# A change to a kernel

A Trainium2 kernel in raw Bass. Each change is traced through the code before it is run; then its result is given, and at the end why.

## The inputs

From the reference program:

~~~python
D_MODEL = 1024
BATCH = 1
SEQ = 256
DEPTH = 2
PLE_DIM = 256
N_HEADS = 16
HEAD_DIM = 64
ATT_DIM = N_HEADS * HEAD_DIM
NSA_KV_HEADS = 4
NSA_KV_DIM = NSA_KV_HEADS * HEAD_DIM
CMP_BLOCK = 32
CMP_STRIDE = 16
CMP_HIDDEN = 256
SEL_BLOCK = 64
SEL_TOPN = 16
WINDOW = 512
NSA_Q_BLOCK = 64
NSA_PROJ = ATT_DIM + 6 * NSA_KV_DIM + 3 * N_HEADS
MOBA_KV_HEADS = 4
MOBA_KV_DIM = MOBA_KV_HEADS * HEAD_DIM
MOBA_BLOCK = 256
MOBA_TOPK = 3
MOBA_Q_BLOCK = 16
N_GROUPS = 4
EXPERTS_PER_GROUP = 8
N_EXPERTS = N_GROUPS * EXPERTS_PER_GROUP
TOPK_IN_GROUP = 2
D_EXPERT = 128
NORM_EPS = 1e-6
FORCED_SCORE = 1e9
DEPTH_2 = 4
N_MIXERS = 3
N_SUB = 3
D_FF = 2816
MACARON_W = 0.5
N_A = (DEPTH_2 + 2) // 3
N_B = (DEPTH_2 + 1) // 3
N_C = DEPTH_2 // 3
N_A_VRES = max(N_A - 1, 0)
RW_HEAD = 64
RW_HEADS = D_MODEL // RW_HEAD
RW_DECAY_LORA = max(32, int(round(1.8 * D_MODEL ** 0.5 / 32)) * 32)
RW_AAA_LORA = max(32, int(round(1.8 * D_MODEL ** 0.5 / 32)) * 32)
RW_GN_EPS = 64e-5
MB_GROUPS = 8
def setup_inputs(seed=0):
    out = dict(first_inputs(seed))
    for name, value in second_inputs(seed + 1).items():
        if name != "x":
            out[name + "_2"] = value
    return out
def setup_inputs(seed=0):
    import zlib
    import numpy as np
    out = dict(_drawn_inputs(seed))
    spreads = {}
    factors = {'a_ck_pos': 3.877,
     'k_norm_shared': 2.956,
     'b_q_norm': 2.739,
     'moe_b_expert': 2.916,
     'rw_w1_2': 8.0,
     'rw_w2_2': 8.0,
     'rw_a0_2': 8.0,
     'rw_k_k_2': 4.356,
     'rw_k_a_2': 4.149,
     'rw_ln_w_2': 7.653,
     'rw_ln_b_2': 8.0,
     'rw_v0_2': 8.0,
     'rw_v1_2': 3.424,
     'rw_v2_2': 3.397,
     'mb_conv_b_2': 8.0,
     'mb_D_2': 5.038,
     'mb_norm_g_2': 5.744,
     'sw_q_norm_2': 8.0,
     'sw_k_norm_2': 8.0,
     'sw_sinks_2': 200.0}
    for name, (base, spread) in spreads.items():
        noise = np.random.default_rng([zlib.crc32(name.encode()), seed]).standard_normal(out[name].shape)
        drawn = base * np.exp(spread * noise) if base else spread * noise
        out[name] = jnp.asarray(drawn.astype(out[name].dtype))
    for name, factor in factors.items():
        out[name] = (out[name] * factor).astype(out[name].dtype)
    return out
~~~

## The kernel

This version passes the check below. Parts that the changes do not touch are left out, as marked.

~~~python
from contextlib import ExitStack
import itertools
import numpy as np
import concourse.bass as bass
import concourse.mybir as mybir
from concourse.alu_op_type import AluOpType as ALU
F32 = mybir.dt.float32
FR = mybir.dt.float32r
I32 = mybir.dt.int32
ACT = mybir.ActivationFunctionType
AX = mybir.AxisListType
T = 256
# ... lines 13 to 16 left out
PIECE = 1024
# ... lines 18 to 25 left out
    cols, at = {}, 0
# ... lines 27 to 82 left out
        at = self.cols
# ... lines 84 to 87 left out
        at = self.size
# ... lines 89 to 93 left out
        for at, rows, cols, fn in self.params:
# ... lines 95 to 98 left out
        for at, rows, cols, fn in self.chunks:
# ... lines 100 to 148 left out
    def up(self, *events, by=1):
        self.count += by
        for event in events:
            self.value[event] = self.count
        return self.sem, by
# ... lines 154 to 159 left out
    def then_inc(self, sem, by):
        return self
class Engine:
    def __init__(self, real, identity):
        self.real, self.identity, self.seen = real, identity, {}
    def wait_ge(self, sem, value):
        if self.real is not None and value > self.seen.get(sem.name, 0):
            self.real.wait_ge(sem, value)
            self.seen[sem.name] = value
# ... lines 169 to 195 left out
    def act(self, out, a, func, bias=0.0, scale=1.0, accum=None):
        if not self.real:
            return Uncounted()
        return self.real.activation(out, a, func, bias=bias, scale=scale, accum_out=accum)
# ... lines 200 to 206 left out
    def tp(self, out, a):
        if not self.real:
            return Uncounted()
        n = a.shape[0]
        base = a.base_partition() if callable(a.base_partition) else a.base_partition
        return self.real.transpose(out, a, self.identity[base:base + n, base:base + n])
# ... lines 213 to 216 left out
        self.at, self.off, self.rows, self.cols, self.dst, self.freed = at, off, rows, cols, dst, []
class Piece:
    def __init__(self, at, raw, hi, lo, chunk, by, old, after):
        self.at, self.raw, self.hi, self.lo, self.chunk = at, raw, hi, lo, chunk
        self.by, self.old, self.after = by, old, after
# ... lines 222 to 231 left out
        self.st, self.name, self.kt, self.groups = st, name, kt, groups
# ... lines 233 to 237 left out
def build_program(nc, stop=None):
# ... lines 239 to 243 left out
    def sb(name, cols, dt=F32, rows=128):
        return ctx.enter_context(nc.sbuf_tensor(name, [rows, cols], dt))
# ... lines 246 to 249 left out
    product, scored, turned, summed, small = (signal(n) for n in ("product", "scored", "turned", "summed", "small"))
    w_hi, x_hi, a_out, a_step = (signal(n) for n in ("w_hi", "x_hi", "a_out", "a_step"))
    w_lo_v, x_lo, v_out, x_new, v_ada, v_step = (
        signal(n) for n in ("w_lo_v", "x_lo", "v_out", "x_new", "v_ada", "v_step"))
# ... lines 254 to 257 left out
    hT = sb("hT", 2048)
# ... lines 259 to 277 left out
    with ExitStack() as other:
        def sc(name, cols, dt):
            return other.enter_context(nc.sbuf_tensor(name, [128, cols], dt))
# ... lines 281 to 284 left out
    with ExitStack() as other:
        other.enter_context(nc.sbuf_tensor("below_hz", [128, 4096], F32))
        hz = other.enter_context(nc.sbuf_tensor("hz", [128, 4096], FR))
        ha = other.enter_context(nc.sbuf_tensor("ha", [128, 4096], FR))
    pb = [ctx.enter_context(nc.psum_tensor(f"pb{i}", [128, 512], F32)) for i in range(8)]
# ... lines 290 to 297 left out
    X3, H3, Q3 = (v3(t, 0, 8, T) for t in (xT, hT, sq))
# ... lines 299 to 315 left out
    class Banks:
# ... lines 317 to 320 left out
        def take(self, e, key, *freed):
            i = self.ids[self.at % len(self.ids)]
            self.at += 1
            return self.hold(e, i, key, *freed)
        def hold(self, e, i, key, *freed):
            for sig, event in self.free[i]:
                e.wait_ge(*sig[event])
            self.free[i], where[key] = freed, i
            return pb[i]
    bk = Banks()
    def bank(*key):
        return pb[where.get(key, 0)]
# ... lines 333 to 335 left out
        at = len(chunks)
# ... lines 337 to 345 left out
    def piece(raw, c, slot, by, after):
        at = npieces[0]
# ... lines 348 to 351 left out
        hi, lo = (wp[:, (2 * slot + j) * PIECE:(2 * slot + j) * PIECE + n] for j in range(2))
        if len(raw.shape) == 3:
            hi, lo = (a.rearrange("p (k n) -> p k n", k=raw.shape[1]) for a in (hi, lo))
        p = Piece(at, raw, hi, lo, c, by, slot_user.get(slot), after)
# ... lines 356 to 423 left out
    def split_hi(e, pieces):
        for p in pieces:
            if p.after is not None:
                e.wait_ge(*p.after[0][p.after[1]])
            if p.old is not None:
                e.wait_ge(*product["used", p.old.at])
            e.wait_ge(*landed(p.chunk))
            e.act(p.hi, p.raw, ACT.Copy).then_inc(*w_hi.up(("piece", p.at)))
    def split_lo_v(e, pieces):
        for p in pieces:
            if "v" in p.by:
                e.wait_ge(*w_hi["piece", p.at])
                e.tt(p.share(p.lo, "v"), p.share(p.raw, "v"), p.share(p.hi, "v"), ALU.subtract).then_inc(
                    *w_lo_v.up(("piece", p.at)))
    def split_lo_g(e, pieces):
        for p in pieces:
            if "g" in p.by:
                e.wait_ge(*w_hi["piece", p.at])
                e.tt(p.share(p.lo, "g"), p.share(p.raw, "g"), p.share(p.hi, "g"), ALU.subtract).then_inc(
# ... lines 443 to 449 left out
    def mm3(e, out, w, x, start, stop):
        e.mm(out, w[0], x[0], start, False, skip=True)
        e.mm(out, w[0], x[1], False, False, skip=True)
        return e.mm(out, w[1], x[0], False, stop, skip=True)
# ... lines 454 to 457 left out
    def lin_pe(e, lin, x, ready, freed, behind=lambda m: None, ahead=0):
        for g in lin.groups:
            for n, m in enumerate(g.ms):
# ... lines 461 to 465 left out
                for part, p in enumerate(g.pieces):
                    split_ready(e, p)
                    for k in range(kk):
                        c = part * kk + k
                        sig, event = ready(c)
                        e.wait_ge(*sig[event])
                        ins = mm3(e, ps[:, 0:T], [a[:, k, n * 128:(n + 1) * 128] for a in (p.hi, p.lo)], x(c),
                                  c == 0, c == lin.kt - 1)
                    over = [("used", p.at)] if n == len(g.ms) - 1 else []
                    ins.then_inc(*product.up(*over, *([key] if part == len(g.pieces) - 1 else [])))
            for m in g.ms:
                behind(m)
    def squares_dve(e, lin, dst, at=0):
# ... lines 479 to 483 left out
    def squares_act(e, lin, dst, sq3, at=0):
# ... lines 485 to 501 left out
    def residual_dve(e, lin):
        for g in lin.groups:
            split_lo_v(e, g.due if g is not lin.groups[-1] else early(lin.st + 1))
            for m in g.ms:
                e.wait_ge(*product[lin.st, lin.name, m])
                e.tt(X3[:, m, :], X3[:, m, :], bank(lin.st, lin.name, m)[:, 0:T], ALU.add).then_inc(
                    *x_new.up((lin.st, m), (lin.st, lin.name, m)))
    def gated_dve(e, lin, l):
        for g in lin.groups:
            split_lo_v(e, g.due if g is not lin.groups[-1] else early(lin.st + 1))
            for m in g.ms:
                e.wait_ge(*product[lin.st, lin.name, m])
                e.stt(X3[:, m, :], bank(lin.st, lin.name, m)[:, 0:T], mod(l, 1, 2, m), X3[:, m, :], ALU.mult,
                      ALU.add).then_inc(*x_new.up((lin.st, m), (lin.st, lin.name, m)))
# ... lines 516 to 540 left out
    def norm_act(e, st):
        e.tables("natural_log_exp_and_others")
        for k in range(KD):
            e.wait_ge(*x_new[st - 1, k])
# ... lines 545 to 550 left out
        ps = bk.take(e, (st, "mean"), (a_out, (st, "minus half")))
# ... lines 552 to 575 left out
    def scaled_dve(e, st, tag, lo, gain):
        e.wait_ge(*v_step[st, "scale"])
        for k in range(KD + 1):
# ... lines 579 to 583 left out
            if k > 0:
                e.wait_ge(*x_hi[st, tag, k - 1])
                e.tt(lo[:, k - 1, :], H3[:, k - 1, :], hi_of(lo)[:, k - 1, :], ALU.subtract).then_inc(
                    *x_lo.up((st, tag, k - 1)))
    def scaled_act(e, st, tag, hi):
        for k in range(KD):
            e.wait_ge(*v_step[st, tag, "h", k])
            e.act(hi[:, k, :], H3[:, k, :], ACT.Copy).then_inc(*x_hi.up((st, tag, k)))
    def hi_of(lo):
        return {id(Hl): Hh, id(Zl): Zh}[id(lo)]
# ... lines 594 to 640 left out
        s.st = st
# ... lines 642 to 644 left out
    def plan_glu(st, units, first, unit, slot0, after, skip=()):
        g = Stage()
        g.st, g.units, g.first, g.pieces, g.split, g.rest, g.ada = st, units, first, [], [], [], {}
# ... lines 648 to 674 left out
                fetch()
            if u > 0 and u >= first and (u % 2 == 0 or u == first + 2 > 2):
                g.ada[u] = plan_ada()
            if first == u > 0:
                fetch()
        assert len(g.pieces) == units
        return g
    sg = [sq[:, 768 + i * 256:768 + (i + 1) * 256] for i in range(3)]
    eh = [ex[:, i * 512:i * 512 + 256] for i in range(3)]
# ... lines 684 to 689 stand in the diff
        def products(u):
            key = (st, "glu", u)
            ps = bk.take(e, key, (v_out, key))
            if u == 0:
                pair = g.pieces[u][0:2]
                for p in pair:
                    split_ready(e, p)
                for k in range(KD):
                    for sig, event in ready(k):
                        e.wait_ge(*sig[event])
                    for b, p in enumerate(pair):
                        ins = mm3(e, ps[:, b * T:(b + 1) * T], part((p.hi, p.lo), k * 128), in_hx(k), k == 0 == b,
                                  k == KD - 1)
                ins.then_inc(*product.up(("used", pair[0].at), ("used", pair[1].at), key))
                return
            for b, p in enumerate(g.pieces[u][0:2]):
                split_ready(e, p)
                for k in range(KD):
                    for sig, event in ready(k):
                        e.wait_ge(*sig[event])
                    ins = mm3(e, ps[:, b * T:(b + 1) * T], part((p.hi, p.lo), k * 128), in_hx(k), k == 0, k == KD - 1)
                ins.then_inc(*product.up(("used", p.at), *([key] if b else [])))
                if b == 0 and u in middle:
                    middle[u]()
        def spread(u):
            key = (st, "cw", u)
            ps = bk.take(e, key, (v_out, key))
            e.wait_ge(*x_lo[st, "cwT"])
            e.mm(ps[:, 0:T], both_rows[:, u:u + 1].to_broadcast([128, 128]), cw, True, True).then_inc(*summed.up(key))
        def down(u):
# ... lines 720 to 733 stand in the diff
                hooks[u]()
            if u == g.first > 0:
                for n in range(u):
                    spread(n)
                for n in range(u):
                    down(n)
                spread(u)
            elif u >= g.first:
                if cw is not None:
                    spread(u)
# ... lines 744 to 749 stand in the diff
        def silu(u):
            if cw:
                e.wait_ge(*v_step[st, "gate", u])
                e.act(sg[u % 3], sg[u % 3], ACT.Silu).then_inc(*a_out.up((st, "silu", u)))
# ... lines 754 to 764 stand in the diff
            if u < len(hooks):
                hooks[u](silu, high)
                continue
            split_hi(e, g.split[u + 1] if u + 1 < g.units else early(st + 1))
            if g.ada.get(u) is not None:
# ... lines 770 to 782 stand in the diff
            e.tt(sg[u % 3], sg[u % 3], bank(st, "glu", u)[:, T:2 * T], ALU.mult).then_inc(*v_out.up((st, "glu", u)))
        def weigh(u):
            e.wait_ge(*v_out[st, "glu", u])
            e.wait_ge(*summed[st, "cw", u])
            e.tt(sg[u % 3], sg[u % 3], bank(st, "cw", u)[:, 0:T], ALU.mult).then_inc(*v_out.up((st, "cw", u)))
        def low(u):
            e.wait_ge(*x_hi[st, "hid", u])
            e.tt(el[u % 3], sg[u % 3], eh[u % 3], ALU.subtract).then_inc(*x_lo.up((st, "hid", u)))
        for u in range(g.units):
            if u < len(hooks):
                hooks[u](gate, up, weigh, low)
                continue
            split_lo_v(e, g.split[u + 1] if u + 1 < g.units else early(st + 1))
            if g.ada.get(u) is not None:
                ada_dve(e, g.ada[u])
            if cw:
                gate(u)
            up(u)
            if cw:
# ... lines 802 to 809 stand in the diff
            if u == g.first:
                e.wait_ge(*x_lo[g.st, "hid", u - 1])
                split_lo_g(e, g.rest)
        split_lo_g(e, early(g.st + 1))
    def head_sums_pe(e, key, base, sq3, n, count, ready):
        ps = bk.take(e, (key, "sum"), (v_step, (key, "sum")))
        for k in range(count):
            sig, event = ready(k)
            e.wait_ge(*sig[event])
            ins = e.mm(ps[base:base + 16, 0:n], half_select(k), sq3[:, k, :], k == 0, k == count - 1)
        ins.then_inc(*summed.up((key, "sum")))
    def head_var_dve(e, key, base, n, mult, add, op1=ALU.add):
        e.wait_ge(*summed[key, "sum"])
        e.wait_ge(*v_step.last)
        ps = bank(key, "sum")[base:base + 16, 0:n]
# ... lines 825 to 829 left out
        ps = bk.take(e, (key, "spread", k), freed)
# ... lines 831 to 850 left out
    def attention_pe(e, st, units, off):
        bk.use([2, 3, 4, 5, 6, 7])
        for i in range(len(units) + 5):
# ... lines 854 to 862 left out
            if 0 <= n < len(units):
                u = units[n]
                hp, m = u.h % 2, u.h // 2
                if u.first and hp == 0:
                    bk.hold(e, m % 2, (st, "o", m), (x_lo, (st, "o", m)))
                o = pb[m % 2][64 * hp:64 * hp + 64, :]
                start = u.first
                if n == 0:
                    repeated_pe(e, pb[m % 2], BEFORE_VALUES)
# ... lines 872 to 882 left out
            if 0 <= n < len(units):
# ... lines 884 to 888 left out
                for j in range(3):
                    ins = e.tp(ps[:, j * 128:(j + 1) * 128], b[:, j * 128:(j + 1) * 128])
                ins.then_inc(*turned.up((st, "p", n)))
# ... lines 892 to 894 left out
    def attention_act(e, st, units, off):
        for i in range(len(units) + 5):
            m = finished(units, i - 5)
            if m is not None:
                e.wait_ge(*product[st, "o", m])
                e.act(Hh[:, m, :], bank(st, "o", m)[:, 0:T], ACT.Copy).then_inc(*x_hi.up((st, "o", m)))
# ... lines 901 to 910 left out
            if 0 <= n < len(units):
                if n >= NB:
                    e.wait_ge(*product[st, "pv", n - NB])
                e.wait_ge(*turned[st, "p", n])
                e.act(att_turned(off, n), bank(st, "p", n)[:, 0:384], ACT.Copy).then_inc(*a_out.up((st, "p", n)))
    def attention_dve(e, st, units, off, bias_ready=None):
        for i in range(len(units) + 5):
# ... lines 918 to 935 left out
            if 0 <= n < len(units):
                u, b, s = units[n], att_scores(off, n), att_stats(off, n)
                if n >= NB:
                    e.wait_ge(*turned[st, "p", n - NB])
# ... lines 940 to 953 left out
    def alibi_pool(e, st, bias):
        e.wait_ge(*x_new[st - 1, 7])
        for h in range(16):
            e.ts(bias[h], C("dist"), -SLOPES[HEADS[h]], None, ALU.mult).then_inc(*g_step.up((st, "bias")))
    def copied_act(e, lin, dst):
        for g in lin.groups:
            split_hi(e, g.due)
            for m in g.ms:
                e.wait_ge(*product[lin.st, lin.name, m])
                e.act(dst[:, m, :], bank(lin.st, lin.name, m)[:, 0:T], ACT.Copy).then_inc(*a_out.up((lin.st, lin.name, m)))
    def nsa(st):
        S = stage(st)
# ... lines 966 to 968 left out
        w = Weights(st, (5, 6, 7), (x_new, (st - 1, 7)), (512, D, dup(1024)), (512, D, dup(1280)), (256, D, cut(1536)),
# ... lines 970 to 998 left out
        units = []
# ... lines 1000 to 1021 left out
        def pe(e):
# ... lines 1023 to 1062 left out
            for qb in range(2):
# ... lines 1064 to 1073 left out
                for h4 in range(4):
                    ps = bk.take(e, (st, "pc", qb, h4), (v_out, (st, "pc", qb, h4)))
                    e.wait_ge(*v_step[st, "cmp", qb])
                    for j in range(4):
                        ins = e.tp(ps[0:15, j * 128:(j + 1) * 128], c3[:, h4 * 4 + j, :])
                    ins.then_inc(*turned.up((st, "pc", qb, h4)))
            attention_pe(e, st, units, a_off)
            lin_pe(e, l_out, in_hx, lambda c: (x_lo, (st, "o", c)), x_new, ahead=BEHIND_NORM)
        def dve(e):
# ... lines 1083 to 1085 left out
            for name in ("ck", "cv"):
                pos = pc(f"{name}_pos", 0, 16)
                for grp in l_win[name].groups:
                    split_lo_v(e, grp.due)
                    for m in grp.ms:
                        e.wait_ge(*product[st, name, m])
                        pv = bank(st, name, m)[:, 0:T].rearrange("p (n k two) -> p two k n", k=8, two=2)
                        for hf in range(2):
                            r = slice(64 * hf, 64 * hf + 64)
                            for kh in range(2):
                                ins = e.tt(win[name][r, kh * 8:(kh + 1) * 8, m * 15:(m + 1) * 15], pv[r, hf, :, kh:kh + 15],
# ... lines 1097 to 1116 left out
            for qb in range(2):
# ... lines 1118 to 1141 left out
                for h4 in range(4):
                    e.wait_ge(*turned[st, "pc", qb, h4])
# ... lines 1144 to 1149 left out
        def act(e):
            split_hi(e, w.first)
            norm_act(e, st)
            norm_root_act(e, st)
            scaled_act(e, st, "h", Hh)
            for name in ("ck", "cv"):
                due_hi(e, l_win[name])
            for n in range(2):
                squares_act(e, l_k[n], kT[:, 2 * n:2 * n + 2], ksq[:, 2 * n:2 * n + 2])
            for name in ("ck", "cv"):
                for m in range(2):
                    e.wait_ge(*product[st, name + "1", m])
                    e.act(hid[name][:, m, :], bank(st, name + "1", m)[:, 0:60], ACT.Gelu_apprx_tanh).then_inc(
                        *a_out.up((st, name + "1", m)))
            e.wait_ge(*v_out[st, "kc", 0])
            e.act(csq[:, 0, :], kcT[:, 0, :], ACT.Square).then_inc(*a_step.up((st, "kc", 0)))
            squares_act(e, l_q, qT, Q3)
            tokens_act(e, "gate", gts, 48, ACT.Sigmoid)
            e.tables("natural_log_exp_and_others")
            for qb in range(2):
                e.wait_ge(*v_step[st, "cdiff", qb])
                e.act(cs, cs, ACT.Exp).then_inc(*a_step.up((st, "cexp", qb)))
                tokens_act(e, ("vS", "vW")[qb], (vS, vW)[qb], 256, ACT.Copy)
            attention_act(e, st, units, a_off)
            split_hi(e, w_out.first)
            last_hi(e, l_out)
# ... lines 1176 to 1183 left out
        S.pe, S.dve, S.act, S.pool = pe, dve, act, pool
    def grouped(st, slots_in, w_kv, w_q, x_kv, t_kv, x_q, t_q, a_off, w_o, slots_out, early, gains, bias, sinks, bias_ready):
# ... lines 1186 to 1189 left out
        w_out = Weights(st, slots_out, (x_new, (st - 1, 7)), (D, D, lambda I, n0, n1: head_rows_of(w_o(I))[:, n0:n1]),
# ... lines 1191 to 1194 left out
        units = []
# ... lines 1196 to 1201 left out
        def pe(e):
# ... lines 1203 to 1206 left out
            for tb in range(2):
                ps = bk.take(e, (st, "v", tb), (a_out, (st, "v", tb)))
                for k in range(KD):
                    p = p_v[k // 4]
                    split_ready(e, p)
                    ins = mm3(e, ps[:, 0:256], [a[:, tb * 128:(tb + 1) * 128] for a in x_kv(k)],
                              (p.hi[:, k % 4, :], p.lo[:, k % 4, :]), k == 0, k == KD - 1)
                    if tb == 1 and k % 4 == 3:
                        ins.then_inc(*product.up(("used", p.at), *([(st, "v", tb)] if k == 7 else [])))
# ... lines 1216 to 1222 left out
            lin_pe(e, l_out, in_hx, lambda c: (x_lo, (st, "o", c)), x_new)
# ... lines 1224 to 1235 left out
        def act(e):
            squares_act(e, l_k, kT, ksq)
            squares_act(e, l_q, qT, Q3)
            for tb in range(2):
                e.wait_ge(*product[st, "v", tb])
                if tb == 0:
                    e.wait_ge(*summed[(st, "k"), "sum"])
                e.act(vv[:, tb, :], bank(st, "v", tb)[:, 0:256], ACT.Copy).then_inc(*a_out.up((st, "v", tb)))
            split_hi(e, w_out.first)
            attention_act(e, st, units, a_off)
            last_hi(e, l_out)
# ... lines 1247 to 1255 left out
        S = stage(st)
# ... lines 1257 to 1270 left out
        def act(e):
            norm_act(e, st)
            norm_root_act(e, st)
            scaled_act(e, st, "kv", Hh)
            scaled_act(e, st, "q", Zh)
            A.act(e)
# ... lines 1277 to 1280 left out
        S.pe, S.dve, S.act, S.pool = pe, dve, act, pool
    def swa(st, l):
        S = stage(st)
# ... lines 1284 to 1296 left out
        def act(e):
            norm_act(e, st)
            norm_root_act(e, st)
            adaln_act(e, st, l, 1, Hh)
            A.act(e)
# ... lines 1302 to 1304 left out
        S.pe, S.dve, S.act, S.pool = pe, dve, act, pool
    def moe(st, l, slot0, after):
        S = stage(st)
# ... lines 1308 to 1312 left out
        S.first = G_.split[0]
# ... lines 1314 to 1321 left out
        wr, wrg = v3(prm, pcol[f"moe_w{l}"], 8, 36), v3(hT, 0, 8, 36)
# ... lines 1323 to 1333 left out
        def pe(e):
            def norm_and_logits():
                bk.hold(e, 0, (st, "mean"), (a_out, (st, "minus half")))
# ... lines 1337 to 1340 left out
                bk.hold(e, 1, (st, "lg"), (v_out, (st, "lg")))
# ... lines 1342 to 1345 left out
            def logits_by_token():
                bk.hold(e, 2, (st, "lgt"), (v_out, (st, "lgt")))
                e.wait_ge(*v_step[st, "lgT"])
                for b in range(2):
                    ins = e.tp(bank(st, "lgt")[:, b * 36:(b + 1) * 36], lgT[:, b * 128:(b + 1) * 128])
                ins.then_inc(*turned.up((st, "lgt")))
            def weights_by_expert():
                bk.hold(e, 3, (st, "cwt"), (v_out, (st, "cwT")))
                e.wait_ge(*v_step[st, "cw"])
                for b in range(2):
                    ins = e.tp(bank(st, "cwt")[0:32, b * 128:(b + 1) * 128], cw[:, b, :])
                ins.then_inc(*turned.up((st, "cwt")))
# ... lines 1358 to 1406 left out
        def dve(e):
            for k in range(KD):
                e.wait_ge(*x_new[st - 1, k])
# ... lines 1410 to 1423 left out
            def choice(gate, up, weigh, low):
                e.wait_ge(*turned[st, "lgt"])
# ... lines 1426 to 1431 left out
            def weighed(gate, up, weigh, low):
                e.wait_ge(*turned[st, "cwt"])
# ... lines 1434 to 1449 left out
            def finish(m, ps):
                e.tt(X3[:, m, :], X3[:, m, :], ps, ALU.add).then_inc(*x_new.up((st, m)))
            glu_dve(e, G_, finish, (norm_and_logits, choice, gates, weighed), True)
        def act(e):
            e.tables("natural_log_exp_and_others")
            for k in range(KD):
                e.wait_ge(*x_new[st - 1, 7])
                e.act(Hh[:, k, :], X3[:, k, :], ACT.Copy, scale=gain(k)).then_inc(*x_hi.up((st, "h", k)))
            def three_units(silu, high):
                split_hi(e, G_.split[1])
                split_hi(e, G_.split[2])
                norm_root_act(e, st)
                split_hi(e, G_.split[3])
            def choice(silu, high):
                for name, a in (("ge", ge), ("e2", e2)):
                    e.wait_ge(*v_step[st, name])
                    e.act(a, a, ACT.Exp).then_inc(*a_step.up((st, name)))
                split_hi(e, G_.rest)
            def gates(silu, high):
                silu(0)
            def weighed(silu, high):
                e.wait_ge(*v_out[st, "cwT"])
                e.act(both_cw[0:32, :], cwT, ACT.Copy).then_inc(*x_hi.up((st, "cwT")))
                silu(1)
                silu(2)
                for u in range(3):
                    high(u)
                split_hi(e, G_.split[4])
                silu(3)
                high(3)
            glu_act(e, G_, (three_units, choice, gates, weighed), True)
        def pool(e):
            for k in range(KD):
                e.wait_ge(*x_new[st - 1, k])
# ... lines 1484 to 1488 left out
        S.pe, S.dve, S.act, S.pool = pe, dve, act, pool
    def ffn(st, l, s, w, slot0, after=None, skip=()):
        S = stage(st)
# ... lines 1492 to 1496 left out
        S.first = G_.split[0]
# ... lines 1498 to 1500 left out
        def dve(e):
# ... lines 1502 to 1506 left out
            def finish(m, ps):
                e.wait_ge(*v_step[st, "half"])
                e.stt(X3[:, m, :], ps, gs[:, 8 + m:9 + m], X3[:, m, :], ALU.mult, ALU.add).then_inc(*x_new.up((st, m)))
            glu_dve(e, G_, finish)
        def act(e):
            norm_act(e, st)
            norm_root_act(e, st)
            adaln_act(e, st, l, s, Hh)
            glu_act(e, G_)
# ... lines 1516 to 1518 left out
        S.pe, S.dve, S.act, S.pool = pe, dve, act, pool
    def ple(st, l):
        S = stage(st)
# ... lines 1522 to 1524 left out
        S.first = w.first
# ... lines 1526 to 1533 left out
        def dve(e):
# ... lines 1535 to 1537 left out
            for g in l_proj.groups:
                split_lo_v(e, g.due if g is not l_proj.groups[-1] else early(st + 1))
                for m in g.ms:
# ... lines 1541 to 1545 left out
                    e.tt(X3[:, m, :], X3[:, m, :], Q3[:, m, :], ALU.add).then_inc(*x_new.up((st, m)))
        def act(e):
            norm_act(e, st)
            norm_root_act(e, st)
            scaled_act(e, st, "h", Hh)
            for g in l_gate.groups:
                split_hi(e, g.due)
                for m in g.ms:
                    e.wait_ge(*product[st, "gate", m])
                    e.act(Q3[:, m, :], bank(st, "gate", m)[:, 0:T], ACT.Sigmoid).then_inc(*a_out.up((st, "gate", m)))
                if g is l_gate.groups[-2]:
                    e.wait_ge(*landed(c_p))
                    e.act(ph, pT, ACT.Copy).then_inc(*x_hi.up((st, "p")))
            last_hi(e, l_proj)
# ... lines 1560 to 1565 left out
        S.pe, S.dve, S.act, S.pool = pe, dve, act, pool
    def mamba(st, l):
        S = stage(st)
# ... lines 1569 to 1573 left out
        S.first = w.first
        l_conv, l_z = w.lin("conv"), w.lin("z")
        w_out = Weights(st, (4, 5, 6, 7), (x_new, (st - 1, 7)),
# ... lines 1577 to 1580 left out
        Xt = [hT, sq]
# ... lines 1582 to 1643 left out
        def pe(e):
# ... lines 1645 to 1647 left out
            for k in range(8):
                e.wait_ge(*x_lo[st, "h", k])
                ins = mm3(e, ps[0:32, 0:T], [a[:, k * 32:(k + 1) * 32] for a in w_dt], in_hx(k), k == 0, k == 7)
            ins.then_inc(*product.up((st, "dt")))
            lin_pe(e, l_conv, in_hx, ready, a_out)
            for n, src in enumerate((dt, acum)):
                ps = bk.take(e, (st, "dtT", n), (v_out, (st, "dtT", n)))
                e.wait_ge(*v_step[st, "acum"])
                for b in range(2):
                    ins = e.tp(ps[:, b * 32:(b + 1) * 32], src[:, b * 128:(b + 1) * 128])
                ins.then_inc(*turned.up((st, "dtT", n)))
            def by_token(m):
                ps = bk.take(e, (st, "xs", m), (v_out, (st, "xs", m)))
                e.wait_ge(*a_step[st, "silu", m])
                for b in range(2):
                    ins = e.tp(ps[:, b * 128:(b + 1) * 128], xsT[:, m, b * 128:(b + 1) * 128])
                ins.then_inc(*turned.up((st, "xs", m)))
            lin_pe(e, l_z, in_hx, ready, a_out, by_token)
            bk.use(range(2, 7))
            for h in range(34):
# ... lines 1668 to 1679 left out
                if h >= 2:
                    n = h - 2
                    m, hp = n // 2, n % 2
                    if hp == 0:
                        bk.hold(e, m % 2, (st, "y", m), (v_out, (st, "y", m)))
                    ob = pb[m % 2][64 * hp:64 * hp + 64]
                    b = Gb[n % 4]
                    if n == 0:
                        repeated_pe(e, pb[0], 19)
# ... lines 1689 to 1693 left out
                for m in ([(h - 5) // 2] if h >= 5 and h % 2 else []) + ([15] if h == 33 else []):
                    if m == 0:
                        bk.hold(e, 7, (st, "squares"), (v_step, (st, "squares")))
                    e.wait_ge(*a_step[st, "y2", m])
                    ins = e.mm(pb[7][0:8, 0:T], selg[:, m // 2 * 8:(m // 2 + 1) * 8], zT[:, m, :], m == 0, m == 15)
# ... lines 1699 to 1707 left out
            lin_pe(e, l_out, lambda m: (yh(m), yl(m)), low_ready, x_new)
        def dve(e):
# ... lines 1710 to 1729 left out
            for n, t in enumerate((dtT, acT)):
                e.wait_ge(*turned[st, "dtT", n])
# ... lines 1732 to 1735 left out
            for g in l_z.groups:
                split_lo_v(e, g.due)
                for m in g.ms:
                    e.wait_ge(*turned[st, "xs", m])
# ... lines 1740 to 1746 left out
            for h in range(34):
# ... lines 1748 to 1766 left out
                if h >= 2 and h % 2:
                    m = (h - 2) // 2
                    e.wait_ge(*product[st, "head", h - 2])
                    e.stt(xsT[:, m, :], xsT[:, m, :], pc("mb_D", m), pb[m % 2][:, 0:T], ALU.mult, ALU.add).then_inc(
# ... lines 1771 to 1773 left out
            e.ts(nv[0:8, :], pb[7][0:8, 0:T], 1.0 / 256, 1e-6, ALU.mult, ALU.add).then_inc(
# ... lines 1775 to 1789 left out
        def act(e):
            norm_act(e, st)
            e.wait_ge(*landed(c_dt))
            e.act(w_dt[0], c_dt.dst, ACT.Copy).then_inc(*x_hi.up((st, "dt weights")))
            norm_root_act(e, st)
            adaln_act(e, st, l, 1, Hh)
            steps = softplus_act(e)
            def silu(c):
                e.wait_ge(*v_step[st, "conv", c])
                e.act(dst(c), acc[c % 3], ACT.Silu).then_inc(*a_step.up((st, "silu", c)))
            for g in l_conv.groups:
                split_hi(e, g.due)
                for c in g.ms:
                    e.wait_ge(*product[st, "conv", c])
                    e.wait_ge(*v_step[st, "conv", c - 3] if c >= 3 else v_step[st, "pad"])
                    e.act(xp[c % 3][:, 3:259], bank(st, "conv", c)[:, 0:T], ACT.Copy).then_inc(*a_out.up((st, "conv", c)))
                    e.wait_ge(*a_out[st, "conv", c])
                    e.act(acc[c % 3], xp[c % 3][:, 0:T], ACT.Identity, scale=pc("conv0", c),
                          bias=pc("conv_b", c)).then_inc(*a_step.up((st, "tap", c)))
                    if c:
                        silu(c - 1)
                    next(steps, None)
            silu(31)
            e.wait_ge(*v_step[st, "acum"])
            e.act(both_cw[0:32, :], acum, ACT.Copy).then_inc(*x_hi.up((st, "acum")))
            for g in l_z.groups:
                split_hi(e, g.due)
                for m in g.ms:
                    e.wait_ge(*product[st, "z", m])
                    e.act(zT[:, m, :], bank(st, "z", m)[:, 0:T], ACT.Silu).then_inc(*a_out.up((st, "z", m)))
            e.tables("natural_log_exp_and_others")
            split_hi(e, w_out.first)
            for h in range(34):
                if h < 32:
                    e.wait_ge(*v_out[st, "seg", h])
                    e.act(Gb[h % 4], Gb[h % 4], ACT.Exp).then_inc(*a_step.up((st, "decay", h)))
                if h >= 2 and h % 2:
                    m = (h - 2) // 2
                    e.wait_ge(*g_step[st, "y", m])
                    e.act(zT[:, m, :], xsT[:, m, :], ACT.Square).then_inc(*a_step.up((st, "y2", m)))
            short_root_act(e, (st, "group"), hr[0:8, :], nv[0:8, :], nt[0:8, :])
            for m in range(16):
                e.wait_ge(*v_out[st, "yn", m])
                e.act(yh(m), xsT[:, m, :], ACT.Copy).then_inc(*x_hi.up((st, "o", m)))
            last_hi(e, l_out)
# ... lines 1835 to 1847 left out
        S.pe, S.dve, S.act, S.pool = pe, dve, act, pool
    def rwkv(st, l, j):
        S = stage(st)
# ... lines 1851 to 1854 left out
        lo = v3(wk, 14336, 2, T)
# ... lines 1856 to 1865 left out
        S.first = w.first
# ... lines 1867 to 1889 left out
        h_g = [(128, lo[:, 0, :]), (32, lo[0:32, 1, :])]
        names = ["M16", "M16T", "Mo32", "Mo64", "ArbT", "ArkT", "AakT", "M2", "M2T", "TI", "TT"]
        uns = [(hp, hf) for hp in range(2) for hf in range(2)]
# ... lines 1893 to 1925 left out
        def pe(e):
# ... lines 1927 to 1961 left out
            def sum_bonus(k):
                if k == 0:
                    bk.hold(e, 1, (st, "bonus"), (v_out, (st, "bonus")))
                e.wait_ge(*v_step[st, "bonus", k])
                ins = e.mm(pb[1][0:16, 0:T], half_select(k), Q3[:, k, :], k == 0, k == 7)
# ... lines 1967 to 1979 left out
            spare_bank = bk.hold(e, 0, (st, "spare"))
# ... lines 1981 to 1983 left out
            lin_pe(e, l_out, in_hz, lambda c: (x_lo, (st, "o", c)), x_new)
# ... lines 1985 to 1997 left out
        def split_mix_act(e, m, hi):
            for k in range(9):
                if k < 8:
# ... lines 2001 to 2003 left out
                    e.act(hi[:, k, :], Q3[:, k, :], ACT.Copy).then_inc(*x_hi.up((st, "mix", m, k)))
                yield
        def dve(e):
# ... lines 2007 to 2042 left out
            def prepared():
                for k in range(8):
# ... lines 2045 to 2063 left out
                    if k == 7:
                        e.wait_ge(*summed[st, "bonus"])
                        e.copy(hr[0:16, :], pb[1][0:16, 0:T]).then_inc(*v_out.up((st, "bonus")))
# ... lines 2067 to 2072 left out
        def act(e):
# ... lines 2074 to 2078 left out
            for lin, dst, mix in ((l_r, r3, split_mix_act(e, 2, Ah)), (l_k, k3, split_mix_act(e, 3, Hh))):
                for g in lin.groups:
                    split_hi(e, g.due)
                    for m in g.ms:
                        e.wait_ge(*product[st, lin.name, m])
                        e.act(dst[:, m, :], bank(st, lin.name, m)[:, 0:T], ACT.Copy).then_inc(
# ... lines 2085 to 2096 left out
            hidden("a1", 0, h_a, 64, ACT.Copy)
            if j:
                hidden("v1", 0, h_v, 32, ACT.Copy)
# ... lines 2100 to 2106 left out
            if j == 0:
                e.wait_ge(*a_out[st, "v", 7])
                e.act(vfirst[:, :], fl["v"], ACT.Copy)
            e.tables("natural_log_exp_and_others")
            def prepared():
                for m in range(8):
                    e.wait_ge(*product[st, "g2", m])
                    e.act(gate3[:, m, :], bank(st, "g2", m)[:, 0:T], ACT.Copy).then_inc(*a_out.up((st, "g2", m)))
# ... lines 2115 to 2164 left out
        def tail_act(e, m):
# ... lines 2166 to 2180 left out
            e.act(Zh[:, m, :], y3[:, m, :], ACT.Copy).then_inc(*x_hi.up((st, "o", m)))
# ... lines 2182 to 2184 left out
        def finish(e, m, step, out):
            e.wait_ge(*a_step[st, m, "root"])
            e.tt(rsb[:, :], nt[:, :], nt[:, :], ALU.mult).then_inc(*step.up())
            e.wait_ge(*step.last)
            e.wait_ge(*a_out[st, m, "minus half"])
            e.tt(rsb[:, :], rsb[:, :], nm[:, :], ALU.mult).then_inc(*step.up())
            e.wait_ge(*step.last)
            e.ts(rsb[:, :], rsb[:, :], 1.5, pc(f"ln_w{j}", m), ALU.add, ALU.mult).then_inc(*step.up())
            e.wait_ge(*step.last)
            e.tt(rsb[:, :], rsb[:, :], nt[:, :], ALU.mult).then_inc(*step.up((st, m, "scale")))
            e.wait_ge(*step[st, m, "scale"])
            e.wait_ge(*g_step[st, "yg", m])
            e.tt(y3[:, m, :], y3[:, m, :], rsb[:, :], ALU.mult).then_inc(*out.up((st, "yn", m)))
        def tail_dve(e, m):
# ... lines 2199 to 2201 left out
            if m >= 6:
                finish(e, m, v_step, v_out)
# ... lines 2204 to 2208 left out
        def tail_pool(e, m):
# ... lines 2210 to 2212 left out
            if m < 6:
                finish(e, m, g_step, g_step)
# ... lines 2215 to 2220 left out
        def pair_pe(e, m, n, mem):
# ... lines 2222 to 2225 left out
            def by_head(a, b, name):
                for hp in range(2):
                    key = (st, m, name, hp)
                    ps = bk.take(e, key, (v_out, key))
                    for hf in range(2):
                        u = 2 * hp + hf
                        ins = e.mm(ps[:, hf * 128:(hf + 1) * 128], a(u), b(u), True, True)
                    ins.then_inc(*small.up(key))
            def turn(x, name, *freed):
                key = (st, m, name)
                ps = bk.take(e, key, *[(sig, key) for sig in freed])
                for u in range(4):
                    ins = e.tp(ps[:, u * 128:(u + 1) * 128], mat[x][:, u, :])
                ins.then_inc(*turned.up(key))
# ... lines 2240 to 2256 left out
            for x3, name in ((a3, "B"), (k3, "K"), (v3_, "V")):
                key = (st, m, name)
                ps = bk.take(e, key, (a_out, key))
                for b in range(2):
                    ins = e.tp(ps[:, b * 128:(b + 1) * 128], x3[:, m, b * 128:(b + 1) * 128])
                ins.then_inc(*turned.up(key))
# ... lines 2263 to 2297 left out
            for u, (hp, hf) in enumerate(uns):
                ins = e.mm(ps[:, hf * 128 + hp * 64:hf * 128 + hp * 64 + 64], mat["AakT"][:, u, :],
                           mem.V[:, hf, 64 * hp:64 * hp + 64], True, True)
# ... lines 2301 to 2312 left out
            py = bk.hold(e, n, (st, m, "y"), (v_out, (st, m, "y")))
            e.wait_ge(*v_out[st, m, "Ark", 1])
            for u, (hp, hf) in enumerate(uns):
                e.mm(py[64 * hp:64 * hp + 64, hf * 128:(hf + 1) * 128], mem.V[:, hf, 64 * hp:64 * hp + 64],
                     mat["ArkT"][:, u, :], hf == 0, False, skip=True)
            for c in range(4):
                hf, c2 = divmod(c, 2)
# ... lines 2320 to 2333 left out
                for hp in range(2):
                    ins = e.mm(ps[rs, hp * 64:(hp + 1) * 64], mat["TT"][:, hp * 2 + hf, rs],
                               mem.W[:, hf, hp * 64:(hp + 1) * 64], True, True)
# ... lines 2337 to 2339 left out
                if c2:
                    for hp in range(2):
                        hs = slice(64 * hp, 64 * hp + 64)
                        ins = e.mm(py[hs, hf * 128:(hf + 1) * 128], mem.U[:, hf, hs], mat["ArbT"][:, hp * 2 + hf, :], False,
                                   c == 3, skip=True)
                    ins.then_inc(*small.up((st, m, "y", c)))
                if c < 3:
                    key = (st, m, "P", c)
                    ps = bk.take(e, key, (v_out, key))
                    for hp in range(2):
                        hs = slice(64 * hp, 64 * hp + 64)
                        e.mm(ps[hs, 0:64], mem.B[rs, hf, hs], mem.U[rs, hf, hs], True, False, skip=True)
                        ins = e.mm(ps[hs, 0:64], mem.K[rs, hf, hs], mem.V[rs, hf, hs], False, True, skip=True)
# ... lines 2353 to 2361 left out
        def pair_dve(e, m, n, mem):
# ... lines 2363 to 2403 left out
            for c in range(4):
                hf, c2 = divmod(c, 2)
                rs = slice(64 * c2, 64 * c2 + 64)
                if c:
# ... lines 2408 to 2410 left out
                    e.tt(mem.W[rs, hf, :], bank(*key)[rs, 0:128], mem.W[rs, hf, :], ALU.add).then_inc(*v_out.up(key))
# ... lines 2412 to 2415 left out
                e.copy(mem.U[rs, hf, :], bank(*key)[rs, 0:128]).then_inc(*v_out.up(key))
# ... lines 2417 to 2446 left out
        def pair_act(e, m, n, mem):
            mat = mem.mat
            def taken(name, x, sig):
                e.wait_ge(*sig[st, m, name])
                e.act(mat[x], four(bank(st, m, name)), ACT.Copy).then_inc(*a_out.up((st, m, name)))
            yield
            taken("M16T", "M16T", turned)
            yield
            for name, dst in (("B", mem.B), ("K", mem.K), ("V", mem.V)):
                e.wait_ge(*turned[st, m, name])
                e.act(dst, two(bank(st, m, name)), ACT.Copy).then_inc(*a_out.up((st, m, name)))
# ... lines 2458 to 2460 left out
            taken("M2T", "M2T", turned)
# ... lines 2462 to 2464 left out
            taken("M4T", "M4T", turned)
# ... lines 2466 to 2469 left out
            taken("TI32", "TI", turned)
# ... lines 2471 to 2474 left out
            taken("TI64", "TI", turned)
# ... lines 2476 to 2493 left out
        S.pe, S.dve, S.act, S.pool = pe, dve, act, pool
# ... lines 2495 to 2522 left out
    def vector_program(e):
# ... lines 2524 to 2533 left out
        for k in range(8):
            e.fill(selg[:, k * 9:k * 9 + 1], 1.0).then_inc(*v_step.up())
            e.fill(selw[0:64, k * 16 + 2 * k:k * 16 + 2 * k + 1], 1.0).then_inc(*v_step.up())
            e.fill(selw[64:128, k * 16 + 2 * k + 1:k * 16 + 2 * k + 2], 1.0).then_inc(
                *x_new.up(*[(-1, i) for i in range(8)]))
        for s in stages:
            s.dve(e)
    def scalar_program(e):
        e.wait_ge(s_in, 48)
        for a in (0, 32):
            e.act(both_rows[a:a + 32, :], ident[a:a + 32, a:a + 32], ACT.Copy).then_inc(*a_step.up("rows"))
        e.act(both_rows[64:128, :], ident[64:128, 0:32], ACT.Copy).then_inc(*a_step.up("rows"))
        e.act(both_cw[64:128, :], C("half")[64:128, 0:256], ACT.Copy, scale=0.0).then_inc(*a_step.up("rows"))
# ... lines 2547 to 2552 left out
    def sync_program(e):
# ... lines 2554 to 2564 left out
        e.wait_ge(*x_new[17, 7])
# ... lines 2566 to 2571 left out
    bk = Banks()
# ... lines 2573 to 2602 left out
~~~

## The check

Each version is built for the chip and then run in the instruction-level simulator with its race detector on. The run must end, and the outputs must be finite and agree with the reference within bounds. A version can fail by a data race, a semaphore race, a deadlock, NaN or inf, wrong values, a read of memory that it has not written, or a refusal by the build. The simulator fills memory that was never written with NaN and refuses most reads of bytes that still belong to an earlier tile.

## Change 1, to the kernel above

~~~diff
--- before.py
+++ after.py
@@ -684,6 +684,8 @@
     el = [ex[:, i * 512 + 256:(i + 1) * 512] for i in range(3)]
     def part(halves, c):
         return [a[:, c:c + 128] for a in halves]
+    def by_token(t, a, b):
+        return hT[:, t * 1024 + a:t * 1024 + b]
     def glu_pe(e, g, ready, hooks=(), cw=None, middle={}):
         st = g.st
         bk.use([4, 5, 6, 7])
@@ -720,14 +722,25 @@
             p = g.pieces[u][2]
             split_ready(e, p)
             e.wait_ge(*x_lo[st, "hid", u])
+            for hf in range(2):
+                for t in range(2):
+                    if u == 0:
+                        bk.hold(e, 2 * hf + t, (st, "y", hf, t), (a_out, (st, "y", hf, t)))
+                    ins = mm3(e, pb[2 * hf + t][:, :], [a[:, t * 128:(t + 1) * 128] for a in (eh[u % 3], el[u % 3])],
+                              [a[:, hf * 512:(hf + 1) * 512] for a in (p.hi, p.lo)], u == 0, u == g.units - 1)
+                    over = [("used", p.at), (st, "down", u)] if hf and t else []
+                    over += [(st, "y", hf, t)] if u == g.units - 1 else []
+                    if over:
+                        ins.then_inc(*product.up(*over))
+        def turn_back():
             for m in range(8):
-                if u == 0 and m % 2 == 0:
-                    y = bk.hold(e, m // 2, (st, "y", m // 2), (x_new, (st, m + 1)))
-                y = pb[m // 2]
-                ins = mm3(e, y[:, (m % 2) * T:(m % 2 + 1) * T], part((p.hi, p.lo), m * 128), (eh[u % 3], el[u % 3]),
-                          u == 0 and m % 2 == 0, u == g.units - 1)
-                if m % 2:
-                    ins.then_inc(*product.up((st, "down", u, m), *([("used", p.at)] if m == 7 else [])))
+                if m % 2 == 0:
+                    ps = bk.hold(e, 4 + m // 2, (st, "yT", m // 2), (x_new, (st, m + 1)))
+                for t in range(2):
+                    e.wait_ge(*a_out[st, "y", m // 4, t])
+                    ins = e.tp(ps[:, (m % 2) * T + t * 128:(m % 2) * T + (t + 1) * 128],
+                               by_token(t, m * 128, (m + 1) * 128))
+                ins.then_inc(*turned.up((st, "yT", m)))
         for u in range(g.units):
             products(u)
             if u < len(hooks):
@@ -744,6 +757,7 @@
                 if u:
                     down(u - 1)
         down(g.units - 1)
+        turn_back()
         bk.use(range(8))
     def glu_act(e, g, hooks=(), cw=False):
         st = g.st
@@ -754,11 +768,11 @@
             else:
                 e.wait_ge(*product[st, "glu", u])
                 if u >= 3:
-                    e.wait_ge(*product[st, "down", u - 3, 7])
+                    e.wait_ge(*product[st, "down", u - 3])
                 e.act(sg[u % 3], bank(st, "glu", u)[:, 0:T], ACT.Silu).then_inc(*a_out.up((st, "silu", u)))
         def high(u):
             if u >= 3:
-                e.wait_ge(*product[st, "down", u - 3, 7])
+                e.wait_ge(*product[st, "down", u - 3])
             e.wait_ge(*v_out[st, "cw" if cw else "glu", u])
             e.act(eh[u % 3], sg[u % 3], ACT.Copy).then_inc(*x_hi.up((st, "hid", u)))
         for u in range(g.units):
@@ -770,13 +784,18 @@
                 ada_act(e, g.ada[u])
             silu(u)
             high(u)
+        for hf in range(2):
+            for t in range(2):
+                e.wait_ge(*product[st, "y", hf, t])
+                e.act(by_token(t, hf * 512, (hf + 1) * 512), pb[2 * hf + t][:, :], ACT.Copy).then_inc(
+                    *a_out.up((st, "y", hf, t)))
     def glu_dve(e, g, finish, hooks=(), cw=False):
         st = g.st
         def gate(u):
             e.wait_ge(*product[st, "glu", u])
             e.wait_ge(*v_step[st, "scale"])
             if u >= 3:
-                e.wait_ge(*product[st, "down", u - 3, 7])
+                e.wait_ge(*product[st, "down", u - 3])
             e.tt(sg[u % 3], bank(st, "glu", u)[:, 0:T], rsb[:, :], ALU.mult).then_inc(*v_step.up((st, "gate", u)))
         def up(u):
             e.wait_ge(*a_out[st, "silu", u])
@@ -802,8 +821,8 @@
                 weigh(u)
             low(u)
         for m in range(8):
-            e.wait_ge(*product[st, "down", g.units - 1, m | 1])
-            finish(m, pb[m // 2][:, (m % 2) * T:(m % 2 + 1) * T])
+            e.wait_ge(*turned[st, "yT", m])
+            finish(m, pb[4 + m // 2][:, (m % 2) * T:(m % 2 + 1) * T])
     def glu_pool(e, g):
         for u in range(1, g.units):
             split_lo_g(e, g.split[u])
~~~

### Trace

1. The diff, hunk by hunk.
 - A helper `by_token` gives views of `hT`: token half t, columns t*1024+a to t*1024+b.
 - `down(u)` now accumulates four [128 tokens, 512] groups into pb[0..3], at index 2*hf+t. It signals `product` once per u, plus a (st,"y",hf,t) event on the last u. `turn_back` transposes `hT` blocks into pb[4..7] and signals `turned` (st,"yT",m).
 - `turn_back()` is called after the last `down`.
 - The `glu_act` waits move from ("down", u-3, 7) to ("down", u-3).
 - `glu_act` gains a tail that copies pb[0..3] to `hT` and signals `a_out`. The `gate` wait is renamed.
 - The final DVE loop waits `turned[st, "yT", m]` in place of `product[..., m | 1]`, and reads pb[4 + m // 2].

2. Shapes in `down`. The stationary operand is `eh[:, t*128:(t+1)*128]`: 128 hidden rows by 128 tokens. The moving operand is `p.hi[:, hf*512:(hf+1)*512]`, 512 columns of a 1024-column piece. The output is 128 by 512 fp32, exactly one 2 KiB bank. For hf=0,t=0 this is bank 0 with features 0..511 of tokens 0..127; for hf=1,t=1 it is bank 3 with features 512..1023 of tokens 128..255. `mm3` gives hi*hi, hi*lo and lo*hi, the same three terms as before with roles exchanged. The contraction is right.

3. Do the start flags lose a partial sum? At u=0 each bank receives one start, from the first of its three matmuls, and each bank holds one group. At a middle u, say 5, start is False for every bank. On the last u the stop flag is set. No second start falls in an open bank, so this closes.

4. Is the release of `p` and of `eh`/`el` early? `over` carries ("used", p.at) and (st,"down",u) only when hf=1 and t=1, on the last matmul of the unit. The Trainium skill's tensor engine page states that matmuls complete in program order, so this event covers all twelve. For u=3, `high` waits ("down", 0) before rewriting `eh[0]`, and `low` follows `x_hi`. The three printed consumers are all renamed. Closed.

5. Bank holds of `down(0)`. Banks 0..3 are held in order 0,1,2,3, each waiting for its prior freed events. In `moe` these include "minus half", "lg", "lgt" and "cwT", whose holds precede `down(0)` in PE order. The new freed event is `a_out` (st,"y",hf,t), signalled by the ACT copy that is the bank's only reader. The next stage therefore waits for that read.

6. Who writes `hT` before the transposes? ACT runs four copies. Copy (hf,t) writes t*1024+hf*512 onwards for 512 columns: 0..511, 1024..1535, 512..1023, 1536..2047. All 2048 columns are written. For m=0 the PE waits `a_out[y,0,0]` and reads 0..127, then `a_out[y,0,1]` and reads 1024..1151. For m=5, m//4=1; it reads 640..767 and 1664..1791, both covered. The index for m=7 ends at 2048, within `hT`.

7. Does the copy overwrite live `H3` data? In `ffn` the lo halves are computed from `H3`, and the first glu products need those halves by `ready`. The y events follow every product, so those readers are finished. In `moe`, `wrg` also lies in `hT` and the logits use it in a hook before unit 0's down. Whether an `ada` helper or the next stage's Pool code touches `hT` lies in left-out lines. On DVE, the next stage comes after all eight `finish` calls, the last of which needs `turned` for m=7, hence all transposes.

8. Does the tail deadlock? The last `down` needs `x_lo[hid]`, issued by DVE before its final loop. ACT issues `high` for the last unit before its tail. PE then finishes y, ACT copies, PE turns, DVE finishes. The chain has no cycle. The holds on banks 4..7 wait for `v_out` glu or cw events, also issued before DVE's final loop. The hold for m=0 frees on x_new (st,1), the second reader of bank 4; m=6 on (st,7). That is correct.

9. Transposes: SBUF fp32 in, PSUM fp32 out, identity at base partition 0, 128 by 128. Blocks land at (m%2)*256+t*128, so bank 4 holds m=0 in columns 0..255 and m=1 in 256..511. No values accumulate. Features land on partitions and tokens on columns, matching `X3[:, m, :]`.

10. Bank sharing in the tail. PE for m=0 writes bank 4 columns 0..255 and signals `turned` (yT,0). It proceeds at once to m=1: no hold runs as m%2=1, and `a_out[y,0,0]` and `a_out[y,0,1]` are already met. It writes bank 4 columns 256..511. DVE meanwhile passes `turned[st,"yT",0]` and runs `finish(0, pb[4][:, 0:256])`, a read of bank 4. Does anything order this read against the m=1 transposes? The next hold is for bank 5 and waits for older events. DVE's wait names m, not m|1. `finish` for ffn adds only "half", for moe nothing. So nothing orders them.

11. Does a disjoint column range save it? The Trainium skill's PSUM page says two engines on one bank and quadrant collide even at different addresses, a TensorE write with a VectorE read included, and that readers get wrong data. Both accesses span all four quadrants. The removed wait had `m | 1`, which held DVE until both halves of a bank were written. The same pattern recurs at m=2, 4 and 6 in banks 5, 6 and 7, in every glu stage.

12. Weighing. Arithmetic, release events, addresses and progress all hold on the printed lines. The unordered pair of step 10 is the fault met first: the m=1 transposes follow directly on the signal that releases the DVE read. The forecast is a PSUM bank conflict between PE and DVE; the remaining doubt is whether the detector judges by bank or by bytes, since the bytes are disjoint and values would otherwise be right.

Verdict before the run: it fails with a data race (chance of passing: 33 in 100).

### Result

The version failed with a data race.

~~~text
PsumBankConflict: PSUM bank conflict (core 0): DVE READ(pb4) and the earlier PE WRITE(pb4) both use PSUM bank 4, partitions 0-31, and nothing orders them: the earlier instruction is PE instruction #3163 and engine DVE is only synchronized with PE instructions through #3161.
Prior Instruction I-5376 :  PE Matmult out=[dt.float32@pb4_set+384:[[512, 128], [1, 128]]] in=[dt.float32@cst_set:[[4064, 128], [1, 128]], dt.float32@hT_set+1152:[[2048, 128], [1, 128]]] start_tensor_calc=True stop_tensor_calc=True is_transpose=True tile_size=(128, 128) tile_position=(0, 0)  update:S[turned]++1
Current Instruction I-30140 : DVE TensorTensor wait:S[turned]>=43 out=[dt.float32@xT_set:[[2048, 128], [1, 256]]] in=[dt.float32@xT_set:[[2048, 128], [1, 256]], dt.float32@pb4_set:[[512, 128], [1, 256]]] op=AluOpType.add  update:S[x_new]++1
~~~

## Trying a fix

Step 10 found this. PE #3163 writes pb4+384 from hT+1152, the second transpose of m=1; the DVE TensorTensor add, at S[turned]>=43, is synchronized only through #3161. `m | 1` supplies the missing wait, and likewise cures banks 5 to 7.

~~~diff
--- before.py
+++ after.py
@@ -822,5 +822,5 @@
             low(u)
         for m in range(8):
-            e.wait_ge(*turned[st, "yT", m])
+            e.wait_ge(*turned[st, "yT", m | 1])
             finish(m, pb[4 + m // 2][:, (m % 2) * T:(m % 2 + 1) * T])
     def glu_pool(e, g):
~~~

Each bank is read only after both of its transposed halves are signalled. PE reaches the odd half without waiting for DVE, and the holds on banks 4 to 7 name older events, so no cycle appears. Event counts are unchanged. The remaining risk is a hidden second fault: left-out code of an `ada` helper or of the next stage that touches `hT` while transposes still read it. Chance of passing: 85 in 100.

The patched version passed the check.

The run confirms that the check passes with `m | 1`; the patched version was not run on a chip. The patch cures the fault in all four banks, because the loop line serves every m. It gives up only the overlap of an even m's `finish` with the next odd m's transposes, which was itself the conflict. The token-major accumulation and `turn_back` stay whole.

## Why change 1 failed

The deciding rule is in the message and the Trainium skill's PSUM page: accesses of two engines to one bank and quadrant must be ordered, whatever the addresses. Before the change, the `product` wait on `m | 1` gave that order.

A chip would be exposed too. That page measured a matmul against a VectorE read as `PSUM_COLLISION`, error 1004, with mostly wrong data for the reader. Whether these instructions would overlap in time was not run.

The trace in hindsight. The forecast was right, and steps 10 and 11 decided it. The doubt in step 12, whether the detector judges by bank or by bytes, is settled: it reported disjoint columns of one bank. The pass of the patched version leaves no other fault reported by this check. Step 7 left the `ada` helper and the next stage's Pool code open, since those lines are left out. Step 5 placed the `moe` holds before `down(0)` partly on hook lines that are not printed.

To carry over. When a change moves a result to a PSUM bank that is filled by several signalled groups, check that each of those writes is ordered with the read, not only the write of the reader's own columns. Either the reader waits for the last write into the bank and quadrants that it reads, as here, or the later write waits for the read.
